# Two-layer block of delta-rule, long-convolution, neighbourhood and differential attention branches

A Trainium2 kernel in raw Bass, and a series of changes to it. Each change is traced through the code, then its result is given.

Each engine runs its own program inside one block and repeats it in a `Fori` over `DEPTH` layers; SP streams weight blocks through the two slots of `raw`, and the Scalar and Vector engines split each block after a layer's first `MOD_BLOCKS` into `w_hi` and `w_lo` for the matmuls. PE projects into the two `psum_a` buffers and uses `M` for the other products and transposes printed, while four branch loops over `HEADS` write `y_hi` and `y_lo`, each followed by a `merge`. Ten Pool DMAs load the constants first, counted on `consts_in`. Engines are ordered by `Signal` objects, whose `wait` computes a target from the layer number and the count per layer. Within the Vector engine, `fence()` issues `dve.drain()` between dependent instructions.

## The inputs

The reference program's inputs, by name, type and shape:

~~~text
x_prompt: float32 [1, 128, 1024]
x_sample: float32 [1, 512, 1024]
state_gdn: float32 [1, 2, 2, 4, 128, 128]
cache_nat_kv: float32 [1, 2, 2, 4, 128, 128]
cache_diff_kv: float32 [1, 2, 2, 4, 128, 128]
c: float32 [1, 1024]
c_ctx: float32 [1024]
w_mod: float32 [2, 1024, 3072]
b_mod: float32 [2, 3072]
g_pre: float32 [2, 1024]
g_post: float32 [2, 1024]
w_in: float32 [2, 1024, 8208]
gdn_conv: float32 [2, 3, 1536]
gdn_a_log: float32 [2, 2, 4]
gdn_dt_bias: float32 [2, 2, 4]
gdn_norm: float32 [2, 128]
hy_conv: float32 [2, 3, 1536]
hy_w1: float32 [2, 33, 64]
hy_b1: float32 [2, 64]
hy_w2: float32 [2, 64, 64]
hy_b2: float32 [2, 64]
hy_w3: float32 [2, 64, 1024]
hy_b3: float32 [2, 1024]
hy_decay: float32 [2, 1024]
hy_skip: float32 [2, 2, 512]
nat_rpb: float32 [2, 4, 15, 31]
diff_lam: float32 [2, 4, 64]
diff_norm: float32 [2, 128]
w_branch: float32 [2, 4, 512, 1024]
w_merge: float32 [2, 1024, 4096]
b_merge: float32 [2, 4096]
w_out: float32 [2, 1024, 1024]
~~~

## The kernel

This version passes the check below. Parts that the changes do not touch are left out, as marked.

~~~python
import concourse.bass as bass
from concourse import mybir
from contextlib import ExitStack
import math
import numpy as np
DEPTH, D, NT, SAMPLE, PROMPT = 2, 1024, 640, 512, 128
TILES, KT, HEADS, W = 5, 8, 4, 128
GRID_W, WIN_R, WIN_C = 64, 8, 16
BANDS, HY_EMB, HY_FF = 16, 33, 64
EPS = 1e-6
LEVELS = 7
SP1 = NT + 1
CONV_TILE = [0, 128, 256, 384, 513]
BIAS_W = 14 * GRID_W
RING, SPLITS = 2, 2
MOD_BLOCKS, BRANCH_BLOCKS, OUT_BLOCKS = 24, 24, 8
SPLIT_BLOCKS = 4 * BRANCH_BLOCKS + OUT_BLOCKS
RAW_BLOCKS = MOD_BLOCKS + SPLIT_BLOCKS
NSMALL = 20
V_PRE, V_POST, V_BMOD, V_GDN, V_DIFF, V_HB1, V_HB2, V_LAM, V_DT, V_ALOG, V_BMERGE, NVEC = (
    0, 8, 16, 40, 41, 42, 43, 44, 45, 53, 61, 93)
MAGIC = 1.5 * 2.0 ** 23
def program(nc, I, O):
    f32, f32r, u8 = mybir.dt.float32, mybir.dt.float32r, mybir.dt.uint8
    ALU, ACT, AX = mybir.AluOpType, mybir.ActivationFunctionType, mybir.AxisListType
    ctx = ExitStack()
    with ctx:
        def sb(name, shape, dt=f32):
            return ctx.enter_context(nc.sbuf_tensor(name, [shape[0], int(np.prod(shape[1:]))], dt))
        def view(t, *dims, at=0):
            n = int(np.prod(dims))
            names = "abcd"[:len(dims)]
            return t[:, at:at + n].rearrange(
                "p (" + " ".join(names) + ") -> p " + " ".join(names),
                **{x: d for x, d in zip(names[:-1], dims[:-1])}) if len(dims) > 1 else t[:, at:at + n]
# ... lines 36 to 48 left out
        tri, strict = view(tri_t, 2, 128), view(strict_t, 2, 128)
        level_t, level_now = sb("level", [128, LEVELS, 384], u8), sb("level_now", [128, 384], u8)
        level, level_v = view(level_t, LEVELS, 384), view(level_now, 3, 128)
        swap = sb("swap", [128, 128])
        dist = sb("dist", [128, TILES])
        neg_half = sb("neg_half", [128, 16])
        small_t = sb("small", [128, DEPTH * HEADS, NSMALL])
        small = view(small_t, DEPTH * HEADS, NSMALL)
        vecs_t = sb("vecs", [128, DEPTH, NVEC])
        vecs = view(vecs_t, DEPTH, NVEC)
# ... lines 59 to 74 left out
        AREA = 16800
        area = sb("area", [128, AREA])
        class Area:
            def __init__(self, at=0):
                self.at = at
            def take(self, *dims):
                n = int(np.prod(dims))
                v = view(area, *dims, at=self.at)
                self.at += n
                assert self.at <= AREA, self.at
                return v
        psum_a = [ctx.enter_context(nc.psum_tensor(f"proj{i}", [128, 1024], f32)) for i in range(2)]
        M = ctx.enter_context(nc.psum_tensor("mix", [128, 2048], f32))
        passed = {n: ctx.enter_context(nc.semaphore(f"passed_{n}")) for n in ("SP", "Pool", "PE", "Activation", "DVE")}
        class Signal:
            all = []
            def __init__(self, name, per_layer, first=0, step=1):
                self.sem = ctx.enter_context(nc.semaphore(name))
                self.name, self.per, self.first, self.step, self.seen = name, per_layer, first, step, 0
                Signal.all.append(self)
            def on(self, instruction, times=1):
                self.seen += times
                instruction.then_inc(self.sem, self.step)
            def wait(self, eng, layer, n):
                eng.wait_ge(self.sem, layer * (self.per * self.step) + n * self.step + self.first)
                eng.sem_inc(passed[eng.engine.name], 1)
        def per_unit(name, k=1, step=1, first=0):
            return Signal(name, HEADS * k, step=step, first=first)
        raw_in = [Signal(f"raw_in{s}", RAW_BLOCKS // RING, step=16) for s in range(RING)]
        hi_ready = Signal("weight_hi_ready", SPLIT_BLOCKS, first=RING)
        lo_ready = Signal("weight_lo_ready", SPLIT_BLOCKS, first=RING)
        block_done = Signal("block_done", SPLIT_BLOCKS, first=SPLITS)
        proj_taken = Signal("proj_taken", SPLIT_BLOCKS, first=2)
        mod_mm = Signal("mod_mm", MOD_BLOCKS, first=RING)
        raw_zero = Signal("raw_zero", 0)
        pad_zero = Signal("pad_zero", 1)
        level_cast = Signal("level_cast", 0)
        x_ss, y_ss = Signal("x_ss", 1), Signal("y_ss", 1)
        rope_in = [Signal(f"rope_in{i}", 1, step=16) for i in range(2)]
        consts_in = Signal("consts_in", 0, step=16)
        layer_in2 = [Signal(f"layer_in{i}", 1, step=16) for i in range(6)]
        cond_ready = Signal("cond_ready", 0)
        mod_ready = Signal("mod_ready", 1)
        x_in = Signal("x_in", 1, step=16)
        x_sq = Signal("x_sq", 1)
        x_rn = Signal("x_rn", 1)
        x_n = Signal("x_n", 1)
        xt_mm = Signal("xt_mm", KT)
        ht_raw = Signal("ht_raw", KT)
        h_ready = Signal("h_ready", KT)
        ab_mm = Signal("ab_mm", 1)
        ab_l = Signal("ab_l", 1)
# ... lines 127 to 140 left out
        A_x0, A_lat = per_unit("A_x0"), per_unit("A_lat")
        A_q, A_qn, A_d = per_unit("A_q", 3 * LEVELS), per_unit("A_qn", 3 * LEVELS), per_unit("A_d", 3 * LEVELS)
        A_x = per_unit("A_x", 3 * LEVELS, first=3)
        A_wt_mm, A_wt, A_s_in = per_unit("A_wt_mm"), per_unit("A_wt"), per_unit("A_s_in", step=16)
        A_va, A_vn, A_sb, A_su = per_unit("A_va", 5), per_unit("A_vn", 5), per_unit("A_sb", 5), per_unit("A_su", 5)
# ... lines 146 to 153 left out
        def attention(n, dma, once, each):
            return {**{k: per_unit(f"{n}_{k}", step=16) for k in dma}, **{k: per_unit(f"{n}_{k}") for k in once},
                    **{k: per_unit(f"{n}_{k}", 5) for k in each}}
        C = attention("C", ("in0", "in1", "in2", "kv0", "kv1"), ("tr", "vt", "pv", "y"),
# ... lines 158 to 190 left out
        X = a.take(2, TILES, 128)
        XT = a.take(2, TILES, 128)
        Qn = a.take(2, TILES, 128)
        vn = a.take(2, 128)
        S = a.take(2, 128)
        S_out = a.take(2, 128)
        Rv = g1
        Rk = view(area, 2, TILES, 128, at=643)
        o_tm = view(area, TILES, 128, at=643 + 2 * NT)
        kd = view(area, 2, TILES, 128, at=A_L0 + NT)
        sq_a = view(area, 2 * NT, at=A_L0 + NT + 3 * NT + 4 * NT + 6 * NT)
        b_ = Area(643)
        F_s, F_p = b_.take(4, 6, 128), b_.take(2, 128)
# ... lines 204 to 220 left out
        PT = c_.take(TILES, 512)
# ... lines 222 to 226 left out
        def raw_uses(n, static):
            if isinstance(n, int):
                return (MOD_BLOCKS + n) // RING + 1
            return n // RING + (MOD_BLOCKS // RING + 1)
        def base(b):
            return b * BRANCH_BLOCKS
        N_CONST = 10 * 16
        block = ctx.enter_context(nc.Block())
        @block.sync
        def _(sp):
            sp.wait_ge(raw_zero.sem, 1)
            with sp.Fori(0, DEPTH) as layer:
                def load(slot, nth, src, n):
                    raw_in[slot].on(sp.dma_start(raw[:, slot, 0:n, :], src), nth)
                hi_ready.wait(sp, layer, 0)
                lo_ready.wait(sp, layer, 0)
                with sp.Fori(0, MOD_BLOCKS // RING) as i:
                    for s in range(RING):
                        mod_mm.wait(sp, layer, i * RING + (s - 1))
                        load(s, MOD_BLOCKS // RING, I["w_mod"][layer, i * RING + s, :, :].rearrange("p (k c) -> p k c", k=8), 8)
                mod_mm.wait(sp, layer, MOD_BLOCKS)
                for b in range(4):
                    with sp.Fori(0, HEADS) as h:
                        for s in range(4):
                            n = h * 4 + (base(b) + s)
                            hi_ready.wait(sp, layer, n - RING + 1)
                            lo_ready.wait(sp, layer, n - RING + 1)
                            load(s % RING, HEADS, I["w_in"][layer, b, h * 4 + s, :, :].rearrange("p (k c) -> p k c", k=8), 8)
                    with sp.Fori(0, 2) as i:
                        for s in range(4):
                            n = i * 4 + (base(b) + 16 + s)
                            hi_ready.wait(sp, layer, n - RING + 1)
                            lo_ready.wait(sp, layer, n - RING + 1)
                            load(s % RING, 2, I["w_mb"][layer, b, i * 4 + s, :, :].rearrange("p (k c) -> p k c", k=12), 12)
                with sp.Fori(0, OUT_BLOCKS // RING) as i:
                    for s in range(RING):
                        n = i * RING + (base(4) + s)
                        hi_ready.wait(sp, layer, n - RING + 1)
                        lo_ready.wait(sp, layer, n - RING + 1)
                        load(s, OUT_BLOCKS // RING, I["w_out"][layer, i * RING + s, :, :].rearrange("p (k c) -> p k c", k=8), 8)
        @block.gpsimd
        def _(pool):
            P = nc.gpsimd
            for dst, src in ((ident, I["ident"]), (ones, I["ones"]), (tri_t, I["tri"]), (strict_t, I["strict"]),
                             (area, I["level"]), (swap, I["swap"]), (dist, I["dist"]), (small_t, I["small"]),
                             (vecs_t, I["vecs"]), (cond_raw, I["cond"])):
                pool.dma_start(dst[:, :] if dst is not area else dst[:, 0:LEVELS * 384], src).then_inc(consts_in.sem, 16)
            P.memset(neg_half[:, :], -0.5)
            raw_zero.on(P.memset(raw_t[:, :], 0.0), 0)
            pool.dma_start(O["x"][0:SAMPLE, :], I["x_sample"]).then_inc(x_back.sem, 16)
            pool.wait_ge(x_back.sem, 16)
            pool.dma_start(O["x"][SAMPLE:NT, :], I["x_prompt"]).then_inc(x_back.sem, 16)
            pool.wait_ge(x_back.sem, 32)
            pool.wait_ge(consts_in.sem, N_CONST)
            x_back.first = 32
            pool.wait_ge(level_cast.sem, 1)
            def power(layer, start_sig, n_wait, done_sig, cols, times):
                start_sig.wait(pool, layer, n_wait)
                done_sig.on(P.tensor_tensor(stat[:, 0:cols], stat[:, 0:cols], neg_half[:, 0:cols], ALU.pow), times)
            with pool.Fori(0, DEPTH) as layer:
                if True:
                    x_back.wait(pool, layer, 0)
                    x_in.on(pool.dma_start(x_tm, O["x"].rearrange("(t p) d -> p t d", p=128)))
                    layer_in2[0].on(pool.dma_start(lam_in[:, :], I["lam"][layer, :, :].to_broadcast([128, 256])))
                    layer_in2[1].on(pool.dma_start(ab_w[:, :], I["ab_w"][layer, :, :]))
                    layer_in2[2].on(pool.dma_start(hy_w12[0:HY_FF, :], I["w12"][layer, :, :]))
                    layer_in2[3].on(pool.dma_start(feat[:, :], I["feat"]))
                power(layer, x_sq, 1, x_rn, 5, 1)
                ab_done.wait(pool, layer, 1)
                h_ready.wait(pool, layer, KT)
                hid_sin.wait(pool, layer, 2)
                pad_zero.on(P.memset(pad, 0.0))
                with pool.Fori(0, HEADS) as h:
# ... lines 300 to 304 left out
                    A_tm.wait(pool, layer, h + 1)
                    for dst in (X, XT):
                        for d in range(2):
                            last = P.tensor_copy(dst[:, d, :, :], ident[:, :].unsqueeze(1).to_broadcast([128, TILES, 128]))
                    A_x0.on(last, HEADS)
                    A_su.wait(pool, layer, h * 5 + 5)
# ... lines 311 to 313 left out
                A_s_out.wait(pool, layer, HEADS)
                for i, (dst, src) in enumerate(((F_s, "F_s"), (F_p, "F_p"), (Fi_s, "Fi_s"), (Fi_p, "Fi_p"))):
                    B_const[i].on(pool.dma_start(dst, I[src].rearrange("p (a b) -> p a b", b=dst.shape[-1]) if len(dst.shape) == 3
                                                 else I[src].rearrange("p (a b c) -> p a b c", b=6, c=128)))
                layer_in2[4].on(pool.dma_start(w3[0:65], I["w3"][layer, :, :].rearrange("p (a b) -> p a b", a=4)))
                layer_in2[5].on(pool.dma_start(dec_abs, I["decay"][layer, :, :].rearrange("o (a b) -> o a b", a=4).to_broadcast([128, 4, 256])))
# ... lines 320 to 351 left out
        def _(pe):
            T = nc.tensor
            pe.sem_inc(block_done.sem, SPLITS)
            pe.sem_inc(mod_mm.sem, RING)
            pe.wait_ge(consts_in.sem, N_CONST)
            def mm(out, l, r, start=True, stop=True):
                return T.matmul(out, l, r, start=start, stop=stop)
            def tr(out, src):
                return T.transpose(out, src, ident[:, :])
            def product(layer, n, static, act_hi, act_lo, kts, w0, out, times):
                s = static % SPLITS
                pairs = ((w_hi, act_hi), (w_hi, act_lo), (w_lo, act_hi))
                for k in range(kts):
                    for j, (w, t) in enumerate(pairs):
                        a, z = (k == 0 and j == 0), (k == kts - 1 and j == 2)
                        mm(out[:, 0:SAMPLE], w[:, s, w0 + k, :], t[:, k, 0:SAMPLE], a, z)
                        last = mm(out[:, SAMPLE:NT], w[:, s, w0 + k, :], t[:, k, SAMPLE:NT], a, z)
                return last
            def project(layer, n, static, times):
                hi_ready.wait(pe, layer, n + 1)
                lo_ready.wait(pe, layer, n + 1)
                proj_taken.wait(pe, layer, n - 1)
                block_done.on(product(layer, n, static, h_hi_v, h_lo_v, KT, 0, psum_a[static % 2], times), times)
            with pe.Fori(0, DEPTH) as layer:
# ... lines 376 to 388 left out
                for j in range(2):
                    src = feat[0:HY_EMB, :] if j == 0 else hid_tmp[0:HY_FF, 0, :]
                    w = hy_w12[0:HY_EMB, 0:HY_FF] if j == 0 else hy_w12[0:HY_FF, HY_FF:2 * HY_FF]
                    if j:
                        hid_sin.wait(pe, layer, 1)
                    mm(M[0:HY_FF, 0:SAMPLE], w, src[:, 0:SAMPLE])
                    hid_mm.on(mm(M[0:HY_FF, SAMPLE:NT], w, src[:, SAMPLE:NT]))
                x_n.wait(pe, layer, 1)
                hid_arg.wait(pe, layer, 2)
# ... lines 398 to 418 left out
                with pe.Fori(0, HEADS) as h:
# ... lines 420 to 450 left out
                    groups = ([(0, t) for t in range(4)], [(1, t) for t in range(4)], [(0, 4), (1, 4)])
                    with pe.Fori(0, LEVELS) as lv:
                        e = h * (3 * LEVELS) + lv * 3
                        for gi, grp in enumerate(groups):
                            A_x.wait(pe, layer, e + (gi + 1 - 3))
                            for j, (d, t) in enumerate(grp):
                                last = mm(M[:, 512 * gi + 128 * j:512 * gi + 128 * j + 128], dec[:, d, t, :], XT[:, d, t, :])
                            A_q.on(last, HEADS * LEVELS)
                        for gi, grp in enumerate(groups):
                            A_qn.wait(pe, layer, e + (1, 3, 3)[gi])
# ... lines 461 to 467 left out
                            A_d.on(last, HEADS * LEVELS)
                    A_x.wait(pe, layer, h * (3 * LEVELS) + 3 * LEVELS)
                    for d in range(2):
                        for t in range(4):
# ... lines 472 to 498 left out
                def merge(b, y_sig):
                    y_sig.wait(pe, layer, HEADS)
                    with pe.Fori(0, 2) as i:
                        for s in range(4):
                            n = i * 4 + (base(b) + 16 + s)
                            step = i * 4 + (8 * b + s)
                            hi_ready.wait(pe, layer, n + 1)
                            lo_ready.wait(pe, layer, n + 1)
                            merged_step.wait(pe, layer, step - 1)
                            br_mm.on(product(layer, n, s, y_hi, y_lo, HEADS, 8, M[:, 1024 * (s % 2):1024 * (s % 2) + NT], 2), 2)
                            project(layer, n, s, 2)
                merge(0, A_y)
                def dft(src_s, src_p, out_w, at):
                    for f in range(6):
                        o = at + (f + f // 3) * out_w
                        for t in range(4):
                            mm(M[:, o:o + out_w], F_s[:, t, f, :], src_s(t), t == 0, t == 3)
                    for j in range(2):
                        o = at + (3 + 4 * j) * out_w
                        last = mm(M[:, o:o + out_w], F_p[:, j, :], src_p)
                    return last
# ... lines 520 to 629 left out
                def back(n):
                    proj_taken.wait(pe, layer, base(4) + n + 1)
                    if n >= 2:
                        ytm.wait(pe, layer, n - 1)
                    for t in range(TILES):
                        last = tr(M[:, 1024 * (n % 2) + 128 * t:1024 * (n % 2) + 128 * t + 128],
                                  y_cm[:, n % 2, 128 * t:128 * t + 128])
                    yt_mm.on(last)
# ... lines 638 to 649 left out
        def _(act):
            A = nc.scalar
            act.sem_inc(hi_ready.sem, RING)
            act.sem_inc(proj_taken.sem, 2)
            act.wait_ge(consts_in.sem, N_CONST)
            act.wait_ge(raw_zero.sem, 1)
            cond_ready.on(A.activation(cond[:, :], cond_raw[:, :], ACT.Silu), 0)
            def copy(out, x, scale=1.0):
                return A.activation(out, x, ACT.Copy, scale=scale)
            def split_hi(layer, n, static, width, times):
                r, s = static % RING, static % SPLITS
                raw_in[r].wait(act, layer, raw_uses(n, static))
                block_done.wait(act, layer, n - SPLITS + 1)
                hi_ready.on(copy(w_hi[:, s, 0:width, :], raw[:, r, 0:width, :]), times)
            def taken(instruction, times):
                proj_taken.on(instruction, times)
            with act.Fori(0, DEPTH) as layer:
# ... lines 667 to 699 left out
                def to_pad(conv, h, j, p):
                    conv.wait(act, layer, h * 3 + j)
                    copy(pad[:, 1:1 + SAMPLE], p[:, 0:SAMPLE])
                    taken(copy(pad[:, 2 + SAMPLE:2 + NT], p[:, SAMPLE:NT]), HEADS)
                def head_block(b, h, j):
                    n = h * 4 + (base(b) + j)
                    split_hi(layer, n + 1, j + 1, 8 if j < 3 else 12, HEADS)
                    block_done.wait(act, layer, n + 1)
                    return psum_a[j % 2]
                with act.Fori(0, HEADS) as h:
# ... lines 710 to 726 left out
                    A_kqt.on(copy(kqT, M[:, 0:1280].rearrange("p (t j c) -> p t j c", t=5, j=2)), HEADS)
                    with act.Fori(0, LEVELS) as lv:
                        e = h * (3 * LEVELS) + lv * 3
                        outs = (Qn[:, 0, 0:4, :], Qn[:, 1, 0:4, :], Qn[:, :, 4, :])
                        for gi in range(3):
                            A_q.wait(act, layer, e + (gi + 1))
                            src = M[:, 512 * gi:512 * gi + (512 if gi < 2 else 256)].rearrange("p (t c) -> p t c", c=128)
                            A_qn.on(copy(outs[gi], src, -1.0), HEADS * LEVELS)
                    A_wt_mm.wait(act, layer, h + 1)
                    A_wt.on(copy(Qn[:, :, 0:4, :], M[:, 0:1024].rearrange("p (d t c) -> p d t c", d=2, t=4), -1.0), HEADS)
# ... lines 737 to 739 left out
                def merge(b):
                    with act.Fori(0, 2) as i:
                        for s in range(4):
                            n = i * 4 + (base(b) + 16 + s)
                            step = i * 4 + (8 * b + s)
                            split_hi(layer, n + 1, s + 1, 12, 2)
                            block_done.wait(act, layer, n + 1)
                            merged_step.wait(act, layer, step - 1)
                            taken(A.activation(gate_sg[:, s % 2, :], psum_a[s % 2][:, 0:NT], ACT.Sigmoid,
                                               bias=vecs[:, layer, bass.ds(i * 4 + (V_BMERGE + 8 * b + s), 1)]), 2)
                merge(0)
                with act.Fori(0, HEADS) as h:
# ... lines 752 to 761 left out
                    for t in range(TILES):
                        last = A.activation(win[:, t, :], dec_abs[:, h, :], ACT.Exp, scale=dist[:, t:t + 1])
                    B_win.on(last, HEADS)
                    B_h_mm.wait(act, layer, h + 1)
# ... lines 766 to 770 left out
                def evacuate(b, X_, h):
                    for j, dst in enumerate((qT, kT, vT, gT)):
                        p = head_block(b, h, j)
                        if j == 3:
                            X_["y"].wait(act, layer, h)
                            taken(A.activation(gT, p[:, 0:NT], ACT.Silu), HEADS)
                        else:
                            taken(copy(dst, p[:, 0:NT], (128.0 if b == 2 else 64.0) ** -0.5 if j == 0 else 1.0), HEADS)
                    X_["tr"].wait(act, layer, h + 1)
                    X_["kv0"].wait(act, layer, h)
# ... lines 781 to 785 left out
                    def probs(m):
                        C["mx"].wait(act, layer, h * 5 + (m + 1))
                        cols = slice(0 if m < 4 else SAMPLE, NT)
                        C["p"].on(A.activation(s_buf[:, m % 2, cols], s_buf[:, m % 2, cols], ACT.Exp, bias=stat[:, m:m + 1],
                                               accum_out=stat[:, 8 + m:9 + m]), HEADS)
# ... lines 791 to 822 left out
                gate_mm.wait(act, layer, 1)
                gate_bc.on(copy(gate_b, M[:, 0:2048].rearrange("p (g c) -> p g c", g=2)))
                for t in range(TILES):
                    A.drain()
                    last = A.activation(psum_a[0][:, :], y_tm[:, t, :], ACT.Square, accum_out=stat[:, t:t + 1])
                y_ss.on(last)
        @block.vector
        def _(dve):
            V = nc.vector
            dve.sem_inc(lo_ready.sem, RING)
            dve.sem_inc(merged_step.sem, 2)
            dve.sem_inc(A_x.sem, 3)
            V.memset(hid_t[64:65, :], 1.0)
            dve.wait_ge(consts_in.sem, N_CONST)
            dve.wait_ge(raw_zero.sem, 1)
            level_cast.on(V.tensor_copy(level_t[:, :], area[:, 0:LEVELS * 384]), 0)
            def tt(out, a_, b_, op):
                return V.tensor_tensor(out, a_, b_, op)
            def mul(out, a_, b_):
                return tt(out, a_, b_, ALU.mult)
            def add(out, a_, b_):
                return tt(out, a_, b_, ALU.add)
            def fence():
                dve.drain()
            def over(v, *shape):
                return v.to_broadcast([128, *shape])
            def per_tile(cols):
                return over(cols.unsqueeze(2), TILES, 128)
            def all_tiles(mask):
                return over(mask.unsqueeze(1), TILES, 128)
            def split_lo(layer, n, static, width, times):
                r, s = static % RING, static % SPLITS
                raw_in[r].wait(dve, layer, raw_uses(n, static))
                hi_ready.wait(dve, layer, n + 1)
                lo_ready.on(tt(w_lo[:, s, 0:width, :], raw[:, r, 0:width, :], w_hi[:, s, 0:width, :].bitcast(f32), ALU.subtract), times)
            def split_y(h, sig):
                fence()
                V.tensor_copy(y_hi[:, h, :], tmp640[:, :])
                fence()
                sig.on(tt(y_lo[:, h, :], tmp640[:, :], y_hi[:, h, :].bitcast(f32), ALU.subtract), HEADS)
            def head_block(layer, b, h, j):
                split_lo(layer, h * 4 + (base(b) + j + 1), j + 1, 8 if j < 3 else 12, HEADS)
            def rms(layer, tile, sq, ss, rn, n_ss, times, done):
                mul(sq, tile, tile)
                fence()
                V.tensor_reduce(stat[:, 0:5], sq, AX.X, ALU.add)
                fence()
                ss.on(V.tensor_scalar(stat[:, 0:5], stat[:, 0:5], 1.0 / 128, EPS, ALU.mult, ALU.add), times)
                rn.wait(dve, layer, n_ss)
                done.on(mul(tile, tile, per_tile(stat[:, 0:5])), times)
            with dve.Fori(0, DEPTH) as layer:
# ... lines 874 to 917 left out
                ab_mm.wait(dve, layer, 1)
                src = M[:, 0:80].rearrange("p (t d k h) -> p k d h t", t=5, d=2, k=2)
                for d in range(2):
                    add(dht(ab(6))[:, d], src[:, 0, d], over(vecs[:, layer, V_DT + 4 * d:V_DT + 4 * d + 4].unsqueeze(2), 4, 5))
                    V.tensor_copy(dht(ab(7))[:, d], src[:, 1, d])
                fence()
                ab_v.on(V.scalar_tensor_tensor(ab(8), ab(6), -1.0, ab(6), ALU.mult, ALU.max))
# ... lines 925 to 939 left out
                def convolve(out, h, first, sig):
                    w = lambda i: small[:, layer * HEADS + h, first + i:first + i + 1]
                    V.tensor_scalar(out, pad[:, 1:1 + SP1], w(1), None, ALU.mult)
                    fence()
                    V.scalar_tensor_tensor(out, pad[:, 0:SP1], w(0), out, ALU.mult, ALU.add)
                    fence()
                    sig.on(V.scalar_tensor_tensor(out, pad[:, 2:2 + SP1], w(2), out, ALU.mult, ALU.add), HEADS)
                with dve.Fori(0, HEADS) as h:
                    def col(i, d, t=None):
                        if t is None:
                            return ab_s[:, bass.ds(h * 5 + (40 * i + 20 * d), 5)]
                        return ab_s[:, bass.ds(h * 5 + (40 * i + 20 * d + t), 1)]
# ... lines 952 to 988 left out
                    A_lat.on(last, HEADS)
                    with dve.Fori(0, LEVELS) as lv:
                        e = h * (3 * LEVELS) + lv * 3
                        fence()
                        V.tensor_copy(level_now[:, :], level[:, lv, :])
                        fence()
                        lower, upper = (over(level_v[:, i, :].unsqueeze(1), 4, 128) for i in range(2))
# ... lines 996 to 1000 left out
                        for gi, job in enumerate(jobs):
                            A_d.wait(dve, layer, e + (gi + 1))
                            for out, mask, data in job:
                                last = V.copy_predicated(out, mask, data)
                            A_x.on(last, HEADS * LEVELS)
                    for n in range(5):
                        ts = (n, 3 - n) if n < 4 else (4, 4)
# ... lines 1008 to 1030 left out
                def merge(b):
                    with dve.Fori(0, 2) as i:
                        for s in range(4):
                            n = i * 4 + (base(b) + 16 + s)
                            step = i * 4 + (8 * b + s)
                            split_lo(layer, n + 1, s + 1, 12, 2)
                            br_mm.wait(dve, layer, step + 1)
                            proj_taken.wait(dve, layer, n + 1)
                            br, out = M[:, 1024 * (s % 2):1024 * (s % 2) + NT], merged[:, i * 4 + s, :]
                            if b == 0:
                                last = mul(out, gate_sg[:, s % 2, :], br)
                            else:
                                fence()
                                mul(tmp640[:, :], gate_sg[:, s % 2, :], br)
                                fence()
                                last = add(out, out, tmp640[:, :])
                            merged_step.on(last, 2)
# ... lines 1048 to 1051 left out
                with dve.Fori(0, HEADS) as h:
                    skip = lambda r: small[:, layer * HEADS + h, 18 + r:19 + r]
                    for j in range(4):
                        head_block(layer, 1, h, j)
# ... lines 1056 to 1065 left out
                    for r in range(2):
# ... lines 1067 to 1072 left out
                        tt(Yf[:, 0:4, :], t1, t2, ALU.subtract)
                        fence()
                        mul(t1, re, Hi)
                        mul(t2, im, Hr)
                        fence()
                        B_y0.on(add(Yf[:, 4:8, :], t1, t2), HEADS)
                        B_inv.wait(dve, layer, h * 2 + (r + 1))
                        if r == 0:
                            for o, c in parts:
                                V.scalar_tensor_tensor(z1[:, o], B_c[:, 0, c], skip(0), M[:, o], ALU.mult, ALU.add)
                            fence()
                            for o, c in parts:
                                last = mul(z1[:, o], z1[:, o], B_c[:, 1, c])
                            B_z1.on(last, HEADS)
                        else:
                            fence()
                            V.scalar_tensor_tensor(tmp640[:, :], z1, skip(1), M[:, 0:NT], ALU.mult, ALU.add)
                            fence()
                            for o, c in parts:
                                mul(tmp640[:, o], tmp640[:, o], B_c[:, 2, c])
                            split_y(h, B_y)
                merge(1)
                with dve.Fori(0, HEADS) as h:
                    for j in range(4):
                        head_block(layer, 2, h, j)
                    C["in2"].wait(dve, layer, h + 1)
                    def logits(m):
                        C["s"].wait(dve, layer, h * 5 + (m + 1))
                        if m >= 2:
                            C["pt_mm"].wait(dve, layer, h * 5 + (m - 1))
                        s = s_buf[:, m % 2, :]
                        if m < 4:
                            add(s[:, 0:SAMPLE], M[:, 0:SAMPLE], bias[:, (6 - 2 * m) * GRID_W:(6 - 2 * m) * GRID_W + SAMPLE])
                        V.tensor_copy(s[:, SAMPLE:NT], M[:, SAMPLE:NT])
                        fence()
                        C["mx"].on(V.tensor_reduce(stat[:, m:m + 1], s if m < 4 else s[:, SAMPLE:NT], AX.X, ALU.max, negate=True), HEADS)
                    logits(0)
                    for m in range(5):
                        if m < 4:
                            logits(m + 1)
                        C["p"].wait(dve, layer, h * 5 + (m + 1))
                        V.reciprocal(stat[:, 16 + m:17 + m], stat[:, 8 + m:9 + m])
                        fence()
                        cols = slice(0 if m < 4 else SAMPLE, NT)
                        C["pn"].on(V.tensor_scalar(s_buf[:, m % 2, cols], s_buf[:, m % 2, cols], stat[:, 16 + m:17 + m], None, ALU.mult), HEADS)
                    C["pv"].wait(dve, layer, h + 1)
                    fence()
                    mul(tmp640[:, :], M[:, 0:NT], gT)
                    split_y(h, C["y"])
                merge(2)
                with dve.Fori(0, HEADS) as h:
                    for j in range(4):
                        head_block(layer, 3, h, j)
                    rope_in[0].wait(dve, layer, 1)
                    rope_in[1].wait(dve, layer, 1)
                    Dd["tr"].wait(dve, layer, h + 1)
                    for i, x_ in enumerate((qT, kT)):
                        mul(rope_tmp, M[:, 512 * i:512 * i + 512], sinT)
                        mul(x_[:, 0:SAMPLE], x_[:, 0:SAMPLE], cosT)
                        fence()
                        last = add(x_[:, 0:SAMPLE], x_[:, 0:SAMPLE], rope_tmp)
                        if i == 0:
# ... lines 1135 to 1140 left out
                                                    M[:, 0:2048].rearrange("p (i c) -> p i c", i=2)[:, :, first:NT],
                                                    AX.X, ALU.max, negate=True), HEADS)
                        Dd["p"].wait(dve, layer, h * 5 + (m + 1))
                        sums, rec = stat[:, 16 + 2 * m:18 + 2 * m], stat[:, 32 + 2 * m:34 + 2 * m]
                        V.reciprocal(rec, sums)
                        fence()
                        V.scalar_tensor_tensor(stat[:, 48 + m:49 + m], sums[:, 0:1], rec[:, 1:2], lam_s[:, 4:5], ALU.mult, ALU.mult)
                        fence()
                        Dd["pn"].on(V.scalar_tensor_tensor(s_buf[:, 0, first:NT], s_buf[:, 1, first:NT], stat[:, 48 + m:49 + m],
                                                           s_buf[:, 0, first:NT], ALU.mult, ALU.add), HEADS)
                        Dd["pv"].wait(dve, layer, h * 5 + (m + 1))
                        Dd["o"].on(V.tensor_scalar(d_o[:, m, :], M[:, 1024:1152], rec[:, 0:1], None, ALU.mult), HEADS)
                    fence()
                    rms(layer, d_o, d_sq.rearrange("p (t c) -> p t c", t=5), Dd["ss"], Dd["rn"], h + 1, HEADS, Dd["on"])
                    Dd["ot"].wait(dve, layer, h + 1)
                    fence()
                    V.scalar_tensor_tensor(tmp640[:, :], M[:, 0:NT], lam_s[:, 5:6], gT, ALU.mult, ALU.mult)
                    split_y(h, Dd["y"])
                merge(3)
                block_done.wait(dve, layer, base(4))
                fence()
                V.tensor_copy(h_hi[:, :], merged_t[:, :])
                fence()
                m_split.on(tt(h_lo[:, :], merged_t[:, :], h_hi[:, :].bitcast(f32), ALU.subtract))
                gate_diag.on(mul(diag, over(ident[:, :].unsqueeze(1), 16, 128),
                                 over(gate_post_t[:, :].unsqueeze(2), 16, 128)))
                for n in range(OUT_BLOCKS):
                    if n < OUT_BLOCKS - 1:
                        split_lo(layer, base(4) + n + 1, n + 1, 8, 1)
                    yt_mm.wait(dve, layer, n + 1)
                    ytm.on(V.tensor_copy(y_tm[:, :, 128 * n:128 * n + 128],
# ... lines 1172 to 1183 left out
def layouts(x):
    f = lambda n: np.ascontiguousarray(np.asarray(x[n]))
    A = np.ascontiguousarray
    def blocks(w):
        *lead, k, n = w.shape
        w = w.reshape(*lead, k // 128, 128, n // 128, 128)
        w = np.moveaxis(w, (-2, -3), (len(lead), len(lead) + 1))
        return w.reshape(*lead, n // 128, 128, k)
# ... lines 1192 to 1197 left out
    rows = lambda v: np.broadcast_to(v.reshape(1, DEPTH, -1), (128, DEPTH, v.size // DEPTH))
    ff = lambda v: np.concatenate([v, np.zeros_like(v)], 1).T.reshape(128, DEPTH, 1)
    lam_init = np.array([0.8 - 0.6 * math.exp(-0.3 * i) for i in range(DEPTH)], np.float32)
    vecs = np.concatenate([
        vec(f("g_pre")), vec(f("g_post")), vec(f("b_mod")), vec(f("gdn_norm")), vec(f("diff_norm")),
        ff(f("hy_b1")), ff(f("hy_b2")), np.broadcast_to(lam_init.reshape(1, DEPTH, 1), (128, DEPTH, 1)),
        rows(f("gdn_dt_bias")), rows(f("gdn_a_log")), vec(f("b_merge"))], 2)
    conv = lambda n: f(n).reshape(DEPTH, 3, 3, HEADS, 128).transpose(4, 0, 3, 2, 1).reshape(128, DEPTH, HEADS, 9)
    skip = f("hy_skip").reshape(DEPTH, 2, HEADS, 128).transpose(3, 0, 2, 1)
    small = np.concatenate([conv("gdn_conv"), conv("hy_conv"), skip], 3)
    w12 = np.zeros((DEPTH, HY_FF, 2 * HY_FF), np.float32)
    w12[:, :HY_EMB, :HY_FF] = f("hy_w1")
    w12[:, :, HY_FF:] = f("hy_w2")
    w3 = np.concatenate([f("hy_w3"), f("hy_b3")[:, None, :]], 1).reshape(DEPTH, 65, 2, HEADS, 128).transpose(0, 1, 3, 2, 4)
    decay = f("hy_decay").reshape(DEPTH, 1, 2, HEADS, 128).transpose(0, 1, 3, 2, 4)
    cond = np.stack([f("c")[0], f("c_ctx")], -1).reshape(KT, 128, 2).transpose(1, 0, 2)
# ... lines 1214 to 1219 left out
    rpb = f("nat_rpb")
    table = np.where(inside, rpb[..., offset], np.float32(-1e30)).astype(rpb.dtype)
    half = lambda a: table[:, :, a:a + 14].transpose(0, 1, 3, 2, 4)
    bias = np.concatenate([half(1), half(0)], 2)
    return {
        "w_mod": blocks(f("w_mod")), "w_in": blocks(w4), "w_out": blocks(f("w_out")),
        "w_mb": A(np.concatenate([w_merge, w_branch], -1)),
        "x_sample": f("x_sample")[0], "x_prompt": f("x_prompt")[0],
        "vecs": A(vecs.reshape(128, -1)), "small": A(small.reshape(128, -1)), "w12": w12,
        "w3": A(w3.reshape(DEPTH, 65, 1024)), "decay": A(decay.reshape(DEPTH, 1, 1024)),
        "cond": A(cond.reshape(128, 16)), "state": A(state.reshape(DEPTH, HEADS, 128, 256)),
        "lam": f("diff_lam").reshape(DEPTH, 1, 256),
        "ab_w": A(w_in[..., 2048:2064].reshape(DEPTH, KT, 128, 16).transpose(0, 2, 1, 3).reshape(DEPTH, 128, 128)),
        "nat_kT": A(nat[:, 0].transpose(0, 1, 3, 2)), "nat_v": A(nat[:, 1]),
        "diff_kT": A(diff[:, 0].transpose(0, 1, 3, 2)), "diff_v": A(diff[:, 1]),
        "bias": A(bias.reshape(DEPTH, HEADS, 128, BIAS_W)),
    }
def constants():
    r, c = np.arange(128)[:, None], np.arange(128)[None, :]
    F = np.float32
    out = {"ident": (r == c).astype(F), "ones": np.ones((128, 128), F),
           "tri": np.concatenate([r <= c, r >= c], 1).astype(F), "strict": np.concatenate([r > c, r < c], 1).astype(F)}
    level = []
    for s in range(LEVELS):
        lower = ((r >> (s + 1)) == (c >> (s + 1))) & (((r >> s) & 1) == 1) & (((c >> s) & 1) == 0)
        level += [lower, lower.T, lower]
    out["level"] = np.concatenate(level, 1).astype(F)
    out["swap"] = ((r ^ 32) == c).astype(F)
    p = np.arange(128)
    out["dist"] = np.stack([-np.abs(p + 128 * t - SAMPLE // 2) / SAMPLE for t in range(4)] + [-np.abs(p - PROMPT // 2) / PROMPT], 1).astype(F)
    feats = []
    for n in (SAMPLE, PROMPT):
        t = np.arange(n, dtype=np.float64) / n
        ang = 2 * math.pi * t[:, None] * np.arange(1, BANDS + 1)
        feats.append(np.concatenate([t[:, None], np.cos(ang), np.sin(ang)], 1).T)
    out["feat"] = np.concatenate(feats, 1).astype(F)
    for name, n in (("s", SAMPLE), ("p", PROMPT)):
        m = 3 * n // 2
        t, k = np.arange(n)[:, None], np.arange(m // 2)[None, :]
        w = 2 * math.pi * (k + 0.5) / m
        re, im = np.cos(w * t), -np.sin(w * t)
        ire, iim = 2 / m * np.cos(w * (t + n // 2)), -2 / m * np.sin(w * (t + n // 2))
        if name == "s":
            fw = np.concatenate([re, im], 1).reshape(4, 128, 6, 128).transpose(1, 0, 2, 3)
            iv = np.concatenate([ire.T, iim.T], 0).reshape(6, 128, n).transpose(1, 0, 2)
        else:
            z = np.zeros((n, 128 - m // 2))
            fw = np.stack([np.concatenate([re, z], 1), np.concatenate([im, z], 1)], 1)
            iv = np.stack([np.concatenate([ire, z], 1).T, np.concatenate([iim, z], 1).T], 1)
        out[f"F_{name}"] = fw.reshape(128, -1).astype(F)
        out[f"Fi_{name}"] = iv.reshape(128, -1).astype(F)
    nf = 16
    inv = 10000.0 ** (-np.arange(nf) / nf)
    t = np.arange(SAMPLE)
    ang = np.concatenate([(t // GRID_W)[:, None] * inv, (t % GRID_W)[:, None] * inv], 1).T
    out["cos"] = np.concatenate([np.cos(ang)] * 4, 0).astype(F)
    out["sin"] = np.concatenate([-np.sin(ang), np.sin(ang)] * 2, 0).astype(F)
    return {k: np.ascontiguousarray(v) for k, v in out.items()}
def kernel(**inputs):
# ... lines 1279 to 1283 left out
    I = {k[3:]: nc.dram_tensor(k, v.shape, mybir.dt.from_np(v.dtype), kind="ExternalInput").ap() for k, v in arrays.items()}
    f32 = mybir.dt.float32
    shapes = {"x": (NT, D), "state": (DEPTH, HEADS, 128, 256), "nat": (DEPTH, 2, HEADS, 128, 128), "diff": (DEPTH, 2, HEADS, 128, 128)}
    O = {k: nc.dram_tensor(f"out_{k}", s, f32, kind="ExternalOutput").ap() for k, s in shapes.items()}
# ... lines 1288 to 1293 left out
~~~

## The check

Each version is built for the chip and then run in the instruction-level simulator with its race detector on. The run must end, and the outputs must be finite and agree with the reference within bounds. A version can fail by a data race (a PSUM bank conflict among them), a semaphore race, a deadlock, NaN or inf, wrong values, a read of memory that it has not written, or a refusal by the build. The simulator fills memory that was never written with NaN and refuses most reads of bytes that still belong to an earlier tile.

## Change 1, to the kernel above

~~~diff
--- before.py
+++ after.py
@@ -108,7 +108,6 @@
         mod_mm = Signal("mod_mm", MOD_BLOCKS, first=RING)
         raw_zero = Signal("raw_zero", 0)
         pad_zero = Signal("pad_zero", 1)
-        level_cast = Signal("level_cast", 0)
         x_ss, y_ss = Signal("x_ss", 1), Signal("y_ss", 1)
         rope_in = [Signal(f"rope_in{i}", 1, step=16) for i in range(2)]
         consts_in = Signal("consts_in", 0, step=16)
@@ -268,9 +267,9 @@
         def _(pool):
             P = nc.gpsimd
             for dst, src in ((ident, I["ident"]), (ones, I["ones"]), (tri_t, I["tri"]), (strict_t, I["strict"]),
-                             (area, I["level"]), (swap, I["swap"]), (dist, I["dist"]), (small_t, I["small"]),
+                             (level_t, I["level"]), (swap, I["swap"]), (dist, I["dist"]), (small_t, I["small"]),
                              (vecs_t, I["vecs"]), (cond_raw, I["cond"])):
-                pool.dma_start(dst[:, :] if dst is not area else dst[:, 0:LEVELS * 384], src).then_inc(consts_in.sem, 16)
+                pool.dma_start(dst[:, :], src).then_inc(consts_in.sem, 16)
             P.memset(neg_half[:, :], -0.5)
             raw_zero.on(P.memset(raw_t[:, :], 0.0), 0)
             pool.dma_start(O["x"][0:SAMPLE, :], I["x_sample"]).then_inc(x_back.sem, 16)
@@ -279,7 +278,6 @@
             pool.wait_ge(x_back.sem, 32)
             pool.wait_ge(consts_in.sem, N_CONST)
             x_back.first = 32
-            pool.wait_ge(level_cast.sem, 1)
             def power(layer, start_sig, n_wait, done_sig, cols, times):
                 start_sig.wait(pool, layer, n_wait)
                 done_sig.on(P.tensor_tensor(stat[:, 0:cols], stat[:, 0:cols], neg_half[:, 0:cols], ALU.pow), times)
@@ -835,7 +833,6 @@
             V.memset(hid_t[64:65, :], 1.0)
             dve.wait_ge(consts_in.sem, N_CONST)
             dve.wait_ge(raw_zero.sem, 1)
-            level_cast.on(V.tensor_copy(level_t[:, :], area[:, 0:LEVELS * 384]), 0)
             def tt(out, a_, b_, op):
                 return V.tensor_tensor(out, a_, b_, op)
             def mul(out, a_, b_):
~~~

The change drops the `level_cast` signal and the staging of the level masks through `area`, so that a Pool DMA writes `I["level"]` directly into `level_t`. Two things are to be checked: whether a DMA from the float32 `I["level"]` into the uint8 `level_t` converts the mask values, and whether the `consts_in` wait alone orders that write before the Vector engine's copy into `level_now`.

`level_t` is declared `u8` with `LEVELS` × 384 = 2688 elements per partition, and `constants()` builds `level` as 128 × 2688 float32 values, each 0.0 or 1.0. The DMA is issued with `pool.dma_start`. The Trainium skill, "DMA: Bandwidth & Descriptors", gives a cast during a DMA to GpSimd's software-generated descriptors, so this queue may convert, and 0.0 and 1.0 become the bytes 0 and 1 exactly.

The loop holds ten pairs and each DMA adds 16, so `consts_in` totals 160, which is `N_CONST`. A wait for the whole total passes only when every DMA has landed. `dve.wait_ge(consts_in.sem, N_CONST)` precedes the layer loop, and `V.tensor_copy(level_now[:, :], level[:, lv, :])` sits inside it, so the copy reads landed masks.

`pool.wait_ge(level_cast.sem, 1)` kept Pool from reusing `area` while the Vector engine read the staged values. That DMA into `area` and that read are both gone, and no printed line still names `level_cast`.

Verdict: it passes the check.

Result: the version passed the check.

## Change 2, on top of change 1

~~~diff
--- before.py
+++ after.py
@@ -1240,7 +1240,7 @@
     for s in range(LEVELS):
         lower = ((r >> (s + 1)) == (c >> (s + 1))) & (((r >> s) & 1) == 1) & (((c >> s) & 1) == 0)
         level += [lower, lower.T, lower]
-    out["level"] = np.concatenate(level, 1).astype(F)
+    out["level"] = np.concatenate(level, 1).astype(np.uint8)
     out["swap"] = ((r ^ 32) == c).astype(F)
     p = np.arange(128)
     out["dist"] = np.stack([-np.abs(p + 128 * t - SAMPLE // 2) / SAMPLE for t in range(4)] + [-np.abs(p - PROMPT // 2) / PROMPT], 1).astype(F)
~~~

The change makes the host build the `level` constant as uint8 in place of float32. Two things are to be checked: whether the DRAM tensor behind `I["level"]` takes its dtype from the array, so that the DMA into `level_t` moves matching elements, and whether the mask values that `copy_predicated` reads through `level_now` stay the same.

The dictionary `I` is filled by `nc.dram_tensor(k, v.shape, mybir.dt.from_np(v.dtype), kind="ExternalInput")`, so a DRAM tensor's dtype is that of its array. `constants()` returns `np.ascontiguousarray(v)`, which keeps uint8. The shape remains 128 × (7 × 3 × 128) = 128 × 2688, and `level_t` is `u8` with 2688 elements per partition. Source and destination therefore agree in dtype and count, the transfer is a plain byte copy, and it still adds 16 to `consts_in`, so the ten DMAs reach `N_CONST` = 160.

`lower` is a boolean array made with `==` and `&`, and `astype(np.uint8)` turns it into 0 and 1. In the version it starts from, the same booleans became 0.0 and 1.0 and the Pool DMA cast them to the bytes 0 and 1. The order `lower`, `lower.T`, `lower` and the 384 columns per level are unchanged. `level_now` is also `u8`, so `copy_predicated` reads identical masks, and every other constant still uses `F`.

Verdict: it passes the check.

Result: the version passed the check.

## Change 3, on top of change 2

~~~diff
--- before.py
+++ after.py
@@ -1113,7 +1113,6 @@
                         cols = slice(0 if m < 4 else SAMPLE, NT)
                         C["pn"].on(V.tensor_scalar(s_buf[:, m % 2, cols], s_buf[:, m % 2, cols], stat[:, 16 + m:17 + m], None, ALU.mult), HEADS)
                     C["pv"].wait(dve, layer, h + 1)
-                    fence()
                     mul(tmp640[:, :], M[:, 0:NT], gT)
                     split_y(h, C["y"])
                 merge(2)
@@ -1150,7 +1149,6 @@
                     fence()
                     rms(layer, d_o, d_sq.rearrange("p (t c) -> p t c", t=5), Dd["ss"], Dd["rn"], h + 1, HEADS, Dd["on"])
                     Dd["ot"].wait(dve, layer, h + 1)
-                    fence()
                     V.scalar_tensor_tensor(tmp640[:, :], M[:, 0:NT], lam_s[:, 5:6], gT, ALU.mult, ALU.mult)
                     split_y(h, Dd["y"])
                 merge(3)
~~~

The change removes the `fence()` before the Vector engine's write of `tmp640` in the `C` head loop and in the `Dd` head loop. Two things are to be checked: whether another drain in the `C` loop separates the last earlier Vector read of `tmp640` from the `mul` that overwrites it, and whether the same holds in the `Dd` loop for its `scalar_tensor_tensor`.

In the `C` loop the last earlier read of `tmp640` is the subtraction in `split_y` of head h − 1, or for head 0 `last = add(out, out, tmp640[:, :])` in `merge(1)`. Before the `mul`, each head runs `logits` five times with one `fence()` each and five passes over `m` with one more, ten drains in all. The Trainium skill, "PSUM — Partial Sum Buffer", says a drain waits until the engine is fully idle, so that read has finished. After the tenth drain the Vector engine issues only the scaling of `s_buf`. `C["pv"]` still precedes the read of `M`, and `split_y` opens with its own `fence()`.

In the `Dd` loop the earlier reader is `split_y` of the previous head or the `add` in `merge(2)`. A `fence()` stands before `rms`, and two stand inside it. After the last one the Vector engine touches only `stat` and `d_o`, so the overwrite of `tmp640` and the read of `lam_s[:, 5:6]` follow finished Vector work. `Dd["ot"]` still orders `M`.

Verdict: it passes the check.

Result: the version passed the check.

## Change 4, on top of change 2

~~~diff
--- before.py
+++ after.py
@@ -1082,7 +1082,6 @@
                                 last = mul(z1[:, o], z1[:, o], B_c[:, 1, c])
                             B_z1.on(last, HEADS)
                         else:
-                            fence()
                             V.scalar_tensor_tensor(tmp640[:, :], z1, skip(1), M[:, 0:NT], ALU.mult, ALU.add)
                             fence()
                             for o, c in parts:
~~~

The change removes the `fence()` before the `scalar_tensor_tensor` that writes `tmp640` in the `r == 1` branch of the `B` head loop. Two things are to be checked: whether another drain separates the `r == 0` writes of `z1` from this instruction's read of them, and whether the previous head's `split_y` has finished reading `tmp640` before this instruction overwrites it.

At `r == 0` the last Vector writes of `z1` are `last = mul(z1[:, o], z1[:, o], B_c[:, 1, c])`. The pass with `r == 1` then issues a `fence()` after `tt(Yf[:, 0:4, :], t1, t2, ALU.subtract)` and another after `mul(t2, im, Hr)`, both ahead of the branch. By the Trainium skill, "PSUM — Partial Sum Buffer", a drain waits until the engine is fully idle, so `z1` is complete. Behind the second drain only the `add` into `Yf[:, 4:8, :]` is issued, and it does not name `z1`. `B_inv.wait(dve, layer, h * 2 + (r + 1))` still orders the read of `M` behind PE.

The previous head's last read of `tmp640` is the subtraction that ends `split_y`. The next head passes two drains at `r == 0`, a third between that branch's two steps, and two more at `r == 1`: at least five before the overwrite. For head 0, `merge(0)` takes the `b == 0` path without `tmp640`, and any user ahead of `merge(0)` precedes the same drains. The `fence()` before `mul(tmp640[:, o], ...)` remains for the result.

Verdict: it passes the check.

Result: the version passed the check.
